# A change to a kernel

A Trainium2 kernel in raw Bass. Each change is traced through the code before it is run; then its result is given, and at the end why.

## The inputs

From the reference program:

~~~python
D_MODEL = 1024
BATCH = 1
SEQ = 512
DEPTH = 1
HEAD_DIM = 64
NSA_HEADS = 6
NSA_KV_HEADS = 2
NSA_GROUP = NSA_HEADS // NSA_KV_HEADS
CMP_BLOCK = 32
CMP_STRIDE = 16
CMP_HIDDEN = 256
SLC_BLOCK = 64
SLC_TOPN = 8
WIN = 512
NSA_QB = 64
FORCE_SCORE = 1e9
DIL_PAIRS = ((128, 1), (512, 4), (2048, 16))
DIL_HPG = 2
DIL_HEADS = DIL_HPG * len(DIL_PAIRS)
DIL_QB = 128
HG_HEADS = 4
HG_DIM = 64
HG_CHUNK = 64
LB_TINY = 1e-30
D_FF = 4 * D_MODEL
PLE_DIM = 256
EPS = 1e-6
NEG = -1e30
NSA_Q_W = NSA_HEADS * HEAD_DIM
NSA_KV_W = NSA_KV_HEADS * HEAD_DIM
DIL_W = DIL_HEADS * HEAD_DIM
HG_W = HG_HEADS * HG_DIM
IN_WIDTHS = (NSA_Q_W,) + (NSA_KV_W,) * 6 + (3 * NSA_HEADS,) + (DIL_W,) * 3 + (HG_W,) * 4
IN_TOTAL = sum(IN_WIDTHS)
MIX_W = NSA_Q_W + DIL_W + HG_W
kernel_name = 'hybrid_nsa_dilated_hgrn2_parallel'
_drawn_inputs = setup_inputs
def setup_inputs(seed: int = 0) -> dict:
    key = jax.random.key(seed)
    ks = jax.random.split(key, 18)
    f32 = jnp.float32
    def nrm(k, shape, fan_in):
        return jax.random.normal(k, shape, f32) * (fan_in ** -0.5)
    def gain(k, shape):
        return 1.0 + 0.05 * jax.random.normal(k, shape, f32)
    return {
        'x': jax.random.normal(ks[0], (BATCH, SEQ, D_MODEL), f32),
        'p': jax.random.normal(ks[1], (DEPTH, BATCH, SEQ, PLE_DIM), f32),
        'w_in': nrm(ks[2], (DEPTH, D_MODEL, IN_TOTAL), D_MODEL),
        'w_out': nrm(ks[3], (DEPTH, MIX_W, D_MODEL), MIX_W),
        'cmp_pos': 0.02 * jax.random.normal(ks[4], (DEPTH, 2, CMP_BLOCK, HEAD_DIM), f32),
        'cmp_w1': nrm(ks[5], (DEPTH, 2, CMP_BLOCK * HEAD_DIM, CMP_HIDDEN), CMP_BLOCK * HEAD_DIM),
        'cmp_w2': nrm(ks[6], (DEPTH, 2, CMP_HIDDEN, HEAD_DIM), CMP_HIDDEN),
        'hg_lb': 0.1 * jax.random.normal(ks[7], (DEPTH, HG_W), f32),
        'g_pre_mix': gain(ks[8], (DEPTH, D_MODEL)),
        'g_post_mix': gain(ks[9], (DEPTH, D_MODEL)),
        'g_pre_mlp': gain(ks[10], (DEPTH, D_MODEL)),
        'g_post_mlp': gain(ks[11], (DEPTH, D_MODEL)),
        'w_up': nrm(ks[12], (DEPTH, D_MODEL, D_FF), D_MODEL),
        'w_down': nrm(ks[13], (DEPTH, D_FF, D_MODEL), D_FF),
        'g_ple': gain(ks[14], (DEPTH, D_MODEL)),
        'w_ple_gate': nrm(ks[15], (DEPTH, D_MODEL, D_MODEL), D_MODEL),
        'w_ple_proj': nrm(ks[16], (DEPTH, PLE_DIM, D_MODEL), PLE_DIM),
    }
def setup_inputs(seed=0):
    import zlib
    import numpy as np
    out = dict(_drawn_inputs(seed))
    spreads = {}
    factors = {'cmp_pos': 6.727, 'g_ple': 23.925}
    for name, (base, spread) in spreads.items():
        noise = np.random.default_rng([zlib.crc32(name.encode()), seed]).standard_normal(out[name].shape)
        drawn = base * np.exp(spread * noise) if base else spread * noise
        out[name] = jnp.asarray(drawn.astype(out[name].dtype))
    for name, factor in factors.items():
        out[name] = (out[name] * factor).astype(out[name].dtype)
    return out
~~~

## The kernel

This version passes the check below. Parts that the changes do not touch are left out, as marked.

~~~python
import concourse.bass as bass
from concourse import mybir
from contextlib import ExitStack
import numpy as np
P = 128
SEQ, DM, DFF, PLE = 512, 1024, 4096, 256
TT = SEQ // P
KT = DM // P
HD = 64
NH, NKV, NG = 6, 2, 3
CB, CS, NC, NCP = 32, 16, 31, 32
CC = 4 * NC + 2
# ... lines 13 to 77 left out
def build(nc, xn, xt, wst, gpre, gvec, gpost, pos, w2, ctab, lmask, eye, out):
# ... lines 79 to 81 left out
    with ctx:
# ... lines 83 to 96 left out
        at = [0]
        def take(n):
            a = at[0]
            at[0] += n
            assert at[0] <= AW, at[0]
            return a
        def view(a, n):
            return arena[:, a:a + n]
        tab = view(take(TB_W), TB_W)
        aT = take(11 * SEQ)
        T = view(aT, 11 * SEQ).rearrange("p (j t) -> p j t", t=SEQ)
        Q0, KS, KW, DQ0, DK0 = 0, 3, 4, 5, 8
        V = view(take(5 * SEQ), 5 * SEQ).rearrange("p (v j e) -> p v j e", v=5, e=P)
        VS, VW, DV0 = 0, 1, 2
        HG = view(take(1024), 1024).rearrange("p (j t) -> p j t", j=2)
        gates = view(take(72), 72)
        small = view(take(272), 272)
        kcT = view(take(NCP), NCP)
        vcR = view(take(128), 128).rearrange("p (k e) -> p k e", k=NKV)
        w2s = view(take(256), 256).rearrange("p (b j e) -> p b j e", b=2, j=2)
        aX = take(9728)
        HQ = view(aX, 1024).rearrange("p (j t) -> p j t", j=2)
        HF = view(aX + 1024, 1024).rearrange("p (j t) -> p j t", j=2)
        HI = view(aX + 2048, 1024).rearrange("p (i c) -> p i c", i=TT)
        tA, tB, tC, tD = (view(aX + 3072 + 1024 * n, 1024) for n in range(4))
        AD = view(aX + 7168, 1024).rearrange("p (h n t) -> p h n t", h=2, t=HGC)
        KKT = tC.rearrange("p (i c) -> p i c", i=TT)
        ST = tC.rearrange("p (j c e) -> p j c e", j=2, c=8)
        DX = HF
        SQ, RS = tA.rearrange("p (j t) -> p j t", j=2), tC.rearrange("p (j t) -> p j t", j=2)
        PT = view(aX, 8192).rearrange("p (a k j t) -> p a k j t", a=2, k=NKV, j=TT)
        SR = view(aX + 8192, SRD * NKV * SEQ).rearrange("p (a n) -> p a n", a=SRD * NKV)
        halves = view(aX + 8192, 2 * NC)
        CSR = view(aX + 7168, 1024).rearrange("p (k t) -> p k t", k=NKV)
        PCT = HG.rearrange("p j t -> p (j t)").rearrange("p (k t) -> p k t", k=NKV)
        VN = HG.rearrange("p j t -> p (j t)").rearrange("p (t v e) -> p t v e", t=TT, v=2)
        DPT = view(aX, 4096).rearrange("p (h i n) -> p h i n", h=2, i=TT)
        XT = view(aX, 4096).rearrange("p (k t) -> p k t", t=SEQ)
        XN = view(aT, 4096).rearrange("p (i n) -> p i n", i=TT)
        all1 = view(aT + 4096, P)
        sqs = view(aX + 4096, 2048).rearrange("p (a n) -> p a n", a=2)
        diag0 = view(aX + 6144, 512).rearrange("p (t n) -> p t n", t=TT)
        aC = aT + DQ0 * SEQ
        KCV = view(aC, 1024).rearrange("p (b t) -> p b t", b=2)
        KD = view(aC + 1024, 1024).rearrange("p (b a u) -> p b a u", b=2, a=2)
        CTS = [u[:, :, :].rearrange("p a t -> p (a t)")[:, 0:16 * CC].rearrange("p (m c) -> p m c", c=CC)
               for u in (Uhi, Ulo)]
        CA = view(aC + 2048, 1024).rearrange("p (b k u) -> p b k u", b=2, k=NKV)
        def cmp_parts(b):
            for mh in range(2):
                yield (8 * mh, CA[:, b].rearrange("p k (m n) -> p m k n", m=8)[:, :, :, mh:mh + NC])
        def cmp_columns(b, m, s):
            return CTS[b][:, m:m + 8, 2 * NC * s:2 * NC * (s + 1)].rearrange("p m (k n) -> p m k n", k=NKV)
        GS = view(aC, 1024)
        CHN = view(aC + 1536, 512).rearrange("p (b j) -> p b j", b=2)
        CHS = view(aC + 2048, 248)
        PC = view(aC + 2048, 768)
        CHa = aC + 2816
        CH = view(CHa, 248).rearrange("p (b j n) -> p b j n", b=2, j=2)
        masks = view(take(7 * HGC), 7 * HGC).bitcast(i32).rearrange("p (l t) -> p l t", t=HGC)
        at[0] = max(at[0], aX + 8192 + SRD * NKV * SEQ)
        ones = view(take(P), P)
        PR = view(TB_NSA, 4096).rearrange("p (i n) -> p i n", i=TT)
        assert TB_NSA + 4096 <= TB_W
        at[0] = TB_W
        H = view(take(4096), 4096).rearrange("p (i n) -> p i n", i=TT)
        Y = view(take(4096), 4096).rearrange("p (i n) -> p i n", i=TT)
        EX = view(take(3072), 3072).rearrange("p (m j n) -> p m j n", m=3, j=2)
        aU = take(4096)
        aR = take(3 * PAN)
        U = view(aU, 4096).rearrange("p (k t) -> p k t", t=SEQ)
        TMP = view(0, 1024).rearrange("p (k t) -> p k t", k=4)
        ACC = {1: Y[:, 0:2, 0:512], 3: Y[:, 0:2, 512:1024], 2: Y[:, 2:4, 0:512], 6: Y[:, 2:4, 512:1024],
               4: EX[:, 0], 5: EX[:, 1], 7: EX[:, 2]}
        SLOT = [raw[:, 0, :], raw[:, 1, :]] + [view(aR + PAN * n, PAN) for n in range(3)]
        gain0 = view(aU, 1024)
        squares0 = view(aU + 2048, 2048).rearrange("p (a n) -> p a n", a=4)
        gain1 = view(0, 1024)
        LATE_AT = (2, 3, 4, 0)
        YG = view(aR, 4096).rearrange("p (i n) -> p i n", i=TT)
        squares = view(aR + 4096, 2048).rearrange("p (a n) -> p a n", a=4)
        Gsig = EX.rearrange("p m j n -> p (m j n)")[:, 0:2048].rearrange("p (a n) -> p a n", a=4)
        ident_s = sb("ident_s", [P, P], fp32)
        gpre_s = sb("gpre_s", [P, KT], fp32)
        gvec_s = sb("gvec_s", [P, 2, KT], fp32)
        pos_s = sb("pos_s", [P, 2, 16], fp32)
        st = sb("st", [P, 64], fp32)
        ident = ident_s[:, :]
        ss_a, bias_a, rs_y, rs_h, ss_h = (st[:, o:o + 8] for o in (0, 8, 16, 24, 48))
        eps, warm = st[:, 56:57], st[:, 57:58]
        rs_sq = st[:, 32:36]
        ntab = tab[:, TB_NSA:TB_NSA + NH * SEQ].rearrange("p (h n) -> p h n", h=NH)
        d0tab = tab[:, TB_D0:TB_D0 + 512].rearrange("p (h n) -> p h n", h=2)
        d12tab = tab[:, TB_D12:TB_D12 + 4 * D12W].rearrange("p (h g n) -> p h g n", h=2, g=2)
        ctb = tab[:, TB_CMP:TB_CMP + 768].rearrange("p (k n) -> p k n", k=NKV)
        rst = V[:, 4, :, :].rearrange("p j e -> p (j e)")
        R = tab[:, TB_RST:TB_RST + SEQ]
        mneg = small[:, 0:64]
        den = small[:, 64:128]
        rden = small[:, 128:192]
        cst = small[:, 192:216]
        csum = small[:, 216:240]
        dec = small[:, 240:256]
        blk = small[:, 256:272]
        raw_in = [sem("raw_in0"), sem("raw_in1")]
# ... lines 202 to 253 left out
        kd_done = sem("kd_done")
# ... lines 255 to 263 left out
        hg_mm = sem("hg_mm")
# ... lines 265 to 272 left out
        st_ev = sem("st_ev")
        ad_mm = sem("ad_mm")
# ... lines 275 to 334 left out
        def t_job(g, c, dst, scale=1.0):
            jobs.append((g, "T", c, P, None, dst, scale))
        def far_job(g, c, dst, scale=1.0):
            jobs.append((g, "F", c, P, None, dst, scale))
        def b_job(g, w, t, parts):
            jobs.append((g, "B", 0, w, t, parts, 1.0))
        def h_job(g, b):
            jobs.append((g, "H", 0, b, None, CHN[0:CC, b, :], 1.0))
        def q_job(g, c, j):
            t_job(g, c, T[:, Q0 + j, :], -HD ** -0.5)
        for j in range(2):
            t_job(0, j * P, HF[:, j, :])
        for j in range(2):
            t_job(1, j * P, HQ[:, j, :])
        for b in range(2):
            t_job(2, b * P, KCV[:, b, :])
        for t in range(TT):
            b_job(4, 402, t, [(0, 256, HI[:, t, :]), (256, P, V[:, VS, t, :]), (384, 18, gates[:, 18 * t:18 * t + 18])])
        for j in range(2):
            t_job(5, j * P, HG[:, j, :])
        q_job(6, 1024, 0)
        t_job(7, 1024, T[:, KS, :])
        q_job(8, 1024, 1)
        h_job(9, 0)
        q_job(9, 1024, 2)
        t_job(10, 1024, T[:, KW, :])
        jobs.append((11, "Q", 1024, P, None, T[:, DQ0, :], -HD ** -0.5))
        far_job(12, 1024, T[:, DQ0 + 1, :], -HD ** -0.5)
        h_job(13, 1)
        far_job(13, 1024, T[:, DQ0 + 2, :], -HD ** -0.5)
        BANK = (0, 1, 2, 3, 0, 1, 2, 3, 0, 1, 2, 3, 1, 2, 3, 0, 1, 2, 3, 1, 0, 2)
        for t in range(TT):
            jobs.append((14, "V", 0, 512, t, (V[:, VW:DV0 + 1, t, :], VN[:, t, :, :]), 1.0))
        for j in range(2):
            (far_job if j else t_job)(16, j * P, T[:, DK0 + j, :])
        far_job(G_PT, 0, T[:, DK0 + 2, :])
        panel_jobs = {g: [n for n, j in enumerate(jobs) if j[0] == g] for g in range(N_IN)}
        SPREAD = panel_jobs[14] + panel_jobs[16] + panel_jobs[17]
        H_JOB = [n for n, j in enumerate(jobs) if j[1] == "H"]
        H_PANELS = range(6, 14)
        NARROW = (*H_PANELS, G_PT)
        def job_bank(n):
            return PB[BANK[n]]
        def bank_free(n):
            return max([m for m in range(n) if BANK[m] == BANK[n]], default=None)
        def scaled(n):
            return jobs[n][1] in ("T", "Q", "F")
        def evac_of(n):
            count = sum(1 for m in range(n + 1) if scaled(m) == scaled(n))
            return (row_evac if scaled(n) else job_evac), count
        def last_scaled(n):
            return max(m for m in range(n) if scaled(m))
        def last_plain(n):
            return max(m for m in range(n) if not scaled(m))
        jobs_by = [sum(1 for j in jobs if j[0] <= g) for g in range(N_IN)]
        LEVEL_AT = {g: g - 2 for g in range(2, 9)}
        STATE = 7
        steps = [("scale0",), ("split", 1), ("norm0",)]
        for g in range(14):
            steps.append(("gemm", g))
            if g == 2:
                steps.append(("level_start",))
            if g == 2:
                steps.append(("split", g + 2))
            if g in LEVEL_AT:
                steps.append(("level_mm", LEVEL_AT[g]))
            if g == 8:
                steps.append(("state_turn",))
            if g == 9:
                steps.append(("state_mm",))
            if g == 10:
                steps.append(("hg_values",))
            if g == 0:
                steps.append(("decay_clip",))
                steps.append(("split", 2))
            if g == 3:
                steps.append(("cmp_im2col",))
            if g == 4:
                steps.append(("cmp_split",))
            if 0 < g < 13 and g != 2:
                steps.append(("split", g + 2))
            if g == 11:
                steps.append(("hg_norm",))
            if g == 0:
                steps.append(("decay",))
            if g in LEVEL_AT and LEVEL_AT[g] + 2 <= 6:
                steps.append(("level", LEVEL_AT[g] + 2))
            if g == 5:
                steps.append(("gates",))
            if g == 7:
                steps.append(("state_decay",))
        steps += [("hidden_gate",), ("nsa",)]
        PAIRS = (3, 14)
        def last_use(g):
            if g in PAIRS:
                return half_done, PAIRS.index(g) + 1
            if g < G_PT:
                return job_done, jobs_by[g]
            if g < G_OUT:
                return y_mm, 7
            if g < G_MLP:
                c = g - G_OUT
                return (half_done, 3 + c // 2) if c % 2 == 0 else (y_mm, 7 + 2 * c + 2)
            if g < G_GATE:
                c = g - G_MLP
                return ((dn_mm, 4), (dn_mm, 8), (f_mm, 8 * PAIRED + 6), (f_mm, 8 * PAIRED + 8))[c]
            c = g - G_GATE
            return (half_done, 5 + c // 2) if c % 2 == 0 else (gt_mm, 2 * c + 2)
        def level_pairs(lev):
            return tC if lev % 2 else tD
        def level_banks(lev):
            return (PB[4], PB[5]) if lev % 2 == 0 else (PB[6], PB[7])
        QUAD = ((0, 0), (1, 1), (0, 1), (1, 0))
        units = [(g, b, i) for g in range(NG) for b in range(2) for i in (3, 0, 2, 1)]
        NU, N_ROWS = len(units), NKV * len(units)
        NA = NU + TT
        TRB, OB, FB = (4, 5), 6, 7
        V_STEPS = (4,) * 8
        T_FROM = 8
        P_FROM = 21
        C_SCORES, C_TURN = 3, 11
        SPLIT_AT = {0: 15, 6: 16, 9: 17, 17: G_PLE}
        OUT_FIRST = (3, 0, 1, 2)
        HALVED = (1, 3, 4, 5, 15, 16, 17, G_PLE)
        PRODUCTS = ((3, 0), (3, 1), (0, 0), (0, 1), (1, 0), (1, 1), (2, 0))
        LATE = (2, 512)
        def products_at(u):
            return [u - P_FROM] if 0 <= u - P_FROM < len(PRODUCTS) else []
        def tile_of(u):
            return units[u][2] if u < NU else u - NU
        V_JOBS, T_JOBS = panel_jobs[14], panel_jobs[16] + panel_jobs[17]
        v_steps = [(n, k) for n in V_JOBS for k in range(KT)]
        fill_of = [v_steps[sum(V_STEPS[:u]):sum(V_STEPS[:u + 1])] for u in range(NU)]
        for m, n in enumerate(T_JOBS):
            for q in range(4):
                fill_of[T_FROM + 4 * m + q] = [(n, 2 * q), (n, 2 * q + 1)]
        def spread_ended(u):
            return [n for n, k in fill_of[u] if k == KT - 1] if u < NU else []
        def pieces(u):
            if NU + 2 <= u < NA:
                return [(5, 2 * (u - NU - 2)), (5, 2 * (u - NU - 2) + 1)]
            n = u - 6
            return [(n // TT, n % TT)] if 0 <= n < 5 * TT else []
        QB = PB[4:] + PB[:4]
        DOB = (0, 1, 2)
        ENDS = [(n % TT, slice(n // TT * 512, (n // TT + 1) * 512), QB[n][:, :]) for n in range(7)]
        ENDS += [(3, slice(512 + 256 * a, 768 + 256 * a), QB[(7, 0)[a]][:, 0:256]) for a in range(2)]
        ORDER = (3, 6, 2, 1, 5, 4, 7)
        SUMS = (6, 2, 1, 5, 7)
        uses = []
        for q in range(PAIRED):
            p = q - 1
            uses += [(q, "u0")] + [(p, 5)] * (q > 0) + [(q, "u1")] + [(p, 4)] * (q > 0) + [(q, "u2")]
            uses += [(p, 7)] * (q > 0) + [(q, "u3"), (q, 3), (q, 6), (q, 2), (q, 1)]
        uses += [(PAIRED, "u0"), (PAIRED - 1, 5), (PAIRED, "u1"), (PAIRED - 1, 4), (PAIRED - 1, 7)]
        USE = {key: n for n, key in enumerate(uses)}
        IN_HALVES = [(q, name) for q, name in uses if name in (6, 2, 1) or name == "u0" and q]
        M_AT = {(q, i): 7 * q + n for q in range(PAIRED) for n, i in enumerate(ORDER)}
        SLOTS = [dict(P=0, Q=2, R=3, S=1, T=4)]
        for q in range(PAIRED):
            a = SLOTS[q]
            SLOTS.append(dict(P=a["T"], Q=a["S"], R=a["Q"], S=a["R"], T=a["P"]))
# ... lines 497 to 539 left out
        def _(sp):
# ... lines 541 to 560 left out
            for g in range(2, G_OUT + 4):
# ... lines 562 to 568 left out
                if g == 4:
                    for b in range(2):
                        sp.wait_ge(kd_done, b + 1)
# ... lines 572 to 621 left out
        def _(pool):
# ... lines 623 to 640 left out
            for b in range(2):
                nc.gpsimd.tensor_copy(KD[:, b].rearrange("p a (m n) -> p a m n", m=8),
                                      KCV[:, b].rearrange("p (n m a) -> p a m n", m=8, a=2)).then_inc(kd_done, 1)
# ... lines 644 to 647 left out
        def _(act):
# ... lines 649 to 685 left out
            for step in steps:
# ... lines 687 to 721 left out
                    else:
                        hi(step[1])
                elif step[0] == "gemm":
                    if step[1] == 0:
                        act.wait_ge(r_mm, 1)
                        nc.scalar.activation(R, PB[4][:, :], ACT.Copy).then_inc(r_done, 1)
                    for n in panel_jobs[step[1]]:
                        _, kind, _, w, tiles, dst, scale = jobs[n]
                        if scaled(n):
                            continue
                        act.wait_ge(job_done, n + 1)
                        src = job_bank(n)[:, :]
                        if kind == "B":
                            for c, cw, part in dst:
                                ins = nc.scalar.activation(part, src[:, c:c + cw], ACT.Copy, scale=rs_h[:, tiles:tiles + 1])
                            ins.then_inc(job_evac, 1)
                            continue
                        nc.scalar.activation(dst, src[0:CC, 0:256], ACT.Copy).then_inc(job_evac, 1)
                elif step[0] == "decay":
                    act.wait_ge(hx, 1)
                    nc.scalar.activation(tB, tA, ACT.Exp, scale=-1.0).then_inc(hy, 1)
                    act.wait_ge(hx, 2)
                    link(nc.scalar.activation(tA, tA, ACT.Exp))
                    nc.scalar.activation(tA, tA, ACT.Ln, bias=1.0).then_inc(hy, 1)
                    act.wait_ge(hy, 1)
                    nc.scalar.activation(tD, tB, ACT.Ln, bias=1.0).then_inc(hy, 1)
                    act.wait_ge(hx, 3)
                    hf = HF.rearrange("p j t -> p (j t)")
                    nc.scalar.activation(hf, hf, ACT.Sigmoid, scale=-1.0).then_inc(hy, 1)
                elif step[0] == "level_start":
                    act.wait_ge(arg_done, 1)
                    nc.scalar.activation(tA, tA, ACT.Exp).then_inc(dec_done, 1)
                elif step[0] == "level":
                    act.wait_ge(arg_done, step[1])
                    nc.scalar.activation(tA, tA, ACT.Exp).then_inc(dec_done, 1)
                elif step[0] == "cmp_split":
                    act.wait_ge(small_in, 48)
                    for b in range(2):
                        act.wait_ge(cmp_in[b], 4 * 16)
                        for m, src in cmp_parts(b):
                            nc.scalar.activation(cmp_columns(b, m, 0), src, ACT.Copy).then_inc(ct_hi, 1)
                        nc.scalar.activation(CTS[b][:, :, 4 * NC], pos_s[:, b, :], ACT.Copy).then_inc(ct_hi, 1)
                elif step[0] == "state_decay":
                    act.wait_ge(arg_done, STATE)
                    nc.scalar.activation(tA, tA, ACT.Exp).then_inc(dec_done, 1)
                    nc.scalar.activation(tB, tB, ACT.Exp).then_inc(dec_done, 1)
                    nc.scalar.activation(dec, blk, ACT.Exp).then_inc(dec_done, 1)
                elif step[0] == "gates":
                    act.wait_ge(*evac_of(last_plain(jobs_by[5])))
                    act.wait_ge(*evac_of(last_scaled(jobs_by[5])))
                    act.wait_ge(ct_lo, 6)
                    nc.scalar.activation(gates, gates, ACT.Sigmoid).then_inc(gate_sig, 1)
                    nc.scalar.activation(GS, HG.rearrange("p j t -> p (j t)"), ACT.Sigmoid).then_inc(gate_sig, 1)
                elif step[0] == "hidden_gate":
                    act.wait_ge(chT_mm, 1)
                    nc.scalar.activation(CHS, PB[OB][:, 0:248], ACT.Sigmoid).then_inc(gate_sig, 1)
                elif step[0] == "state_turn":
                    for a in range(2):
                        act.wait_ge(kt_mm, a + 1)
                        nc.scalar.activation(KKT[:, 2 * a:2 * a + 2, :], PB[6 + a][:, :].rearrange("p (i c) -> p i c", i=2),
                                             ACT.Copy).then_inc(kt_ev, 1)
                    act.wait_ge(qk_done, STATE + 1)
                    for j in range(2):
                        nc.scalar.activation(DX[:, j, :].rearrange("p (e c) -> p e c", c=8),
                                             dec[:, 8 * j:8 * j + 8].unsqueeze(1).broadcast_to([P, HD, 8]),
                                             ACT.Copy).then_inc(dx_done, 1)
                elif step[0] == "state_mm":
                    act.wait_ge(ps_mm, 1)
                    for cp in range(2):
                        nc.scalar.activation(tA.rearrange("p (n a) -> p n a", a=2)[:, :, cp], PB[4 + cp][:, :],
                                             ACT.Copy).then_inc(ps_ev, 1)
                elif step[0] == "hg_values":
                    act.wait_ge(hg_mm, 7)
                    for j in range(2):
                        act.wait_ge(st_done, j + 1)
                        nc.scalar.activation(ST[:, j], tD[:, j * SEQ:(j + 1) * SEQ].rearrange("p (e c) -> p c e", c=8),
                                             ACT.Copy).then_inc(st_ev, 1)
                    act.wait_ge(hgo_mm, 1)
                    for cp in range(2):
                        nc.scalar.activation(tA.rearrange("p (n a u) -> p n a u", a=2, u=HGC)[:, :, cp, :],
                                             PB[4 + cp][:, :].rearrange("p (n u) -> p n u", u=HGC),
                                             ACT.Square).then_inc(hgo_sq, 1)
                elif step[0] == "hg_norm":
                    for j in range(2):
                        act.wait_ge(ms_mm, j + 1)
                        link(nc.scalar.activation(RS[:, j, :], PB[6 + j][:, :], ACT.Ln, bias=eps))
                    nc.scalar.activation(tC, tC, ACT.Exp, scale=-0.5).then_inc(rs_done, 1)
                elif step[0] == "nsa":
                    def t_copy(u):
                        i, a = tile_of(u), (u // TT) % 2
                        if u % TT == 0 and u >= 2 * TT:
                            act.wait_ge(pv_done, u // TT - 1)
                        if u >= NU:
                            lo_i = P if i == 0 else 0
                            for k in range(NKV):
                                act.wait_ge(t_mm, NKV * u + k + 1)
                                nc.scalar.activation(DPT[:, k, i, lo_i:512], PB[TRB[k]][:, lo_i:512], ACT.Copy).then_inc(t_ev, 1)
                            return
                        for k in range(NKV):
                            act.wait_ge(t_mm, NKV * u + k + 1)
                            nc.scalar.activation(PT[:, a, k, 0:i + 1, i * P:(i + 1) * P],
# ... lines 823 to 844 left out
                    for u in range(NA + 2):
# ... lines 846 to 880 left out
                        if u == 3:
                            for j in range(2):
                                act.wait_ge(oh_done, 1)
                                nc.scalar.activation(Uhi[:, 3 + j, :], tD[:, j * SEQ:(j + 1) * SEQ],
# ... lines 885 to 1059 left out
        def _(dve):
# ... lines 1061 to 1105 left out
                if count > 1:
                    dve.wait_ge(wsum, 5 * q + count - 1)
                elif q:
                    dve.wait_ge(use_lo, USE[q - 1, 7] + 1)
                else:
                    dve.wait_ge(lo_done, G_OUT + 4)
                if count in (3, 4):
                    dve.wait_ge(use_lo, USE[q, 3 if count == 3 else 2] + 1)
                V2.tensor_tensor(at_slot(q, into), at_slot(q, one), at_slot(q, other), op).then_inc(wsum, 1)
            def left_sum(q, i):
                n = 5 * q + SUMS.index(i)
                dve.wait_ge(f_sq, 8 * q + (4 if i == 6 else 8))
                if n:
                    dve.wait_ge(usum, n)
                if i == 6 and q:
                    dve.wait_ge(op_lo, 2 * M_AT[q - 1, 1] + 2)
                elif i in (1, 5):
                    dve.wait_ge(op_lo, 2 * M_AT[q, 6 if i == 1 else 3] + 2)
                into, one, other, op = {6: (TMP, (1, 0), (0, 0), ALU.subtract),
                                        2: (quarter_u(1, 0), (1, 0), (1, 1), ALU.add),
                                        1: (TMP, (0, 0), (1, 1), ALU.add),
                                        5: (quarter_u(0, 0), (0, 0), (0, 1), ALU.add),
                                        7: (quarter_u(0, 1), (0, 1), (1, 1), ALU.subtract)}[i]
                V2.tensor_tensor(into, quarter_u(*one), quarter_u(*other), op).then_inc(usum, 1)
            def left_low(q, i, h):
                dve.wait_ge(op_hi, 2 * M_AT[q, i] + h + 1)
                V2.tensor_tensor(piece(Ulo, q, i, h), M_LEFT[i][:, 2 * h:2 * h + 2, :],
                                 piece(Uhi, q, i, h).bitcast(fp32), ALU.subtract).then_inc(op_lo, 1)
            def accumulate(q, i):
                m = M_AT[q, i]
                dve.wait_ge(m_mm, m + 1)
                if q:
                    dve.wait_ge(m_acc, 2 * M_AT[q - 1, i] + 2)
                else:
                    dve.wait_ge(acc_zero, 2)
                for j in range(2):
                    V2.tensor_tensor(ACC[i][:, j, :], ACC[i][:, j, :], QB[4 + 2 * (m % 2) + j][:, :],
                                     ALU.add).then_inc(m_acc, 1)
            def level_args(lev):
                dve.wait_ge(hg_k, 1)
                if lev > 1:
                    dve.wait_ge(qk_done, lev - 1)
                L = LEVELS[lev - 1]
                tb = tB.rearrange("p (n a u) -> p n a u", a=2, u=L // 2)
                ta = tA.rearrange("p (n a u) -> p n a u", a=2, u=L // 2)
                mid = tb[:, :, 0, L // 2 - 1:L // 2].broadcast_to([P, 1024 // L, L // 2])
                V2.tensor_tensor(ta[:, :, 1, :], tb[:, :, 1, :], mid, ALU.subtract).then_inc(dve_seq, 1)
                V2.tensor_tensor(ta[:, :, 0, :], mid, tb[:, :, 0, :], ALU.subtract).then_inc(arg_done, 1)
                seq[0] += 1
            def level_products(lev):
                dve.wait_ge(dec_done, lev)
                if lev > 2:
                    dve.wait_ge(hg_mm, lev - 1)
                L = LEVELS[lev - 1]
                e, d, q, f = (v.rearrange("p (n a u) -> p n a u", a=2, u=L // 2) for v in (
                    level_pairs(lev), tA, HQ.rearrange("p j t -> p (j t)"), HF.rearrange("p j t -> p (j t)")))
                link(V2.tensor_tensor(e[:, :, 1, :], q[:, :, 1, :], d[:, :, 1, :], ALU.mult))
                V2.tensor_tensor(e[:, :, 0, :], f[:, :, 0, :], d[:, :, 0, :], ALU.mult).then_inc(qk_done, 1)
            def scale_rows(n, bank):
                _, kind, _, _, _, dst, scale = jobs[n]
                dve.wait_ge(job_done, n + 1)
                if kind == "T":
                    V2.scalar_tensor_tensor(out=dst, in0=bank[:, :], scalar=scale, in1=R, op0=ALU.mult,
                                            op1=ALU.mult).then_inc(row_evac, 1)
                    return
                if kind == "F":
                    V2.scalar_tensor_tensor(out=dst.rearrange("p (r u) -> p u r", r=DIL),
                                            in0=bank[:, :].rearrange("p (u r) -> p u r", r=DIL), scalar=scale,
                                            in1=R.rearrange("p (u r) -> p u r", r=DIL), op0=ALU.mult,
                                            op1=ALU.mult).then_inc(row_evac, 1)
                    return
                for i in range(TT):
                    c = slice(i * P, (i + 1) * P)
                    ins = V2.scalar_tensor_tensor(out=dst[:, c].rearrange("p (r u) -> p u r", u=32),
                                                  in0=bank[:, c].rearrange("p (u r) -> p u r", r=DIL), scalar=scale,
                                                  in1=R[:, c].rearrange("p (u r) -> p u r", r=DIL), op0=ALU.mult,
                                                  op1=ALU.mult)
                ins.then_inc(row_evac, 1)
            for step in steps:
                if step[0] == "gemm":
                    if step[1] == 0:
                        dve.wait_ge(r_done, 1)
                    if step[1] == 11:
                        dve.wait_ge(hg_gated, 1)
                    for n in panel_jobs[step[1]]:
                        if scaled(n) and step[1] != 1:
                            scale_rows(n, job_bank(n))
                elif step[0] == "norm0":
                    dve.wait_ge(eye_in, 16)
                    link(V2.memset(halves[96:P, :], 1.0))
                    V2.tensor_tensor(halves[0:4 * NC, :], ident_s[0:4 * NC, 0:2 * NC], ident_s[0:4 * NC, 2 * NC:4 * NC],
                                     ALU.add).then_inc(halves_set, 1)
                    for t in range(TT):
                        dve.wait_ge(x_rms, t + 1)
                        link(V2.reciprocal(rs_h[:, t:t + 1], rs_h[:, t:t + 1]))
                        V2.tensor_scalar(diag0[:, t, :], ident, rs_h[:, t:t + 1], None, ALU.mult).then_inc(x_diag, 1)
                elif step[0] == "scale0":
                    dve.wait_ge(gain_in, 16)
                    for k in range(KT):
                        if k in (0, 2):
                            c = slice(k * 256, k * 256 + 512)
                            dve.wait_ge(w_hi, k // 2 + 1)
                            V2.tensor_tensor(Wlo[:, 0, c], raw[:, 0, c], Whi[:, 0, c].bitcast(fp32),
# ... lines 1209 to 1227 left out
                elif step[0] == "decay":
# ... lines 1229 to 1231 left out
                    V2.tensor_scalar(tC, hf, X_SPLIT, None, ALU.is_lt).then_inc(hx, 1)
# ... lines 1233 to 1236 left out
                    link(V2.scalar_tensor_tensor(out=tA, in0=tA, scalar=LOG_TINY - X_SPLIT, in1=tC,
                                                 op0=ALU.add, op1=ALU.mult))
                    dve.wait_ge(hy, 3)
                    link(V2.tensor_tensor(tA, tA, tD, ALU.subtract))
# ... lines 1241 to 1252 left out
                elif step[0] == "level":
# ... lines 1254 to 1266 left out
                elif step[0] == "state_mm":
                    dve.wait_ge(ps_ev, 2)
                    dve.wait_ge(dx_done, 2)
                    for j in range(2):
                        s = slice(j * SEQ, (j + 1) * SEQ)
                        V2.tensor_tensor_scan(tD[:, s], DX[:, j, :], tA[:, s], 0.0, ALU.mult, ALU.add).then_inc(st_done, 1)
# ... lines 1273 to 1280 left out
                elif step[0] == "level_mm":
                    lev = step[1]
                    dve.wait_ge(hg_mm, lev + 1)
                    for h in range(2):
                        dve.wait_ge(*((z_done, 3) if lev == 0 else (hg_ev, 2 * (lev - 1) + h + 1)))
                        into, of = AD[:, h], level_banks(lev)[h][:, :].rearrange("p (n t) -> p n t", t=HGC)
                        where = masks[:, lev, :].unsqueeze(1).broadcast_to([P, 8, HGC])
                        if lev == 6:
# ... lines 1289 to 1310 left out
                elif step[0] == "nsa":
# ... lines 1312 to 1314 left out
                    def hg_out():
                        dve.wait_ge(rs_done, 1)
                        dve.wait_ge(hgo_ev, 2)
                        V2.tensor_tensor(tD, tB, tC, ALU.mult).then_inc(oh_done, 1)
                    def hg_lo():
                        for j in range(2):
                            dve.wait_ge(mix_hi, j + 1)
                            V2.tensor_tensor(Ulo[:, 3 + j, :], tD[:, j * SEQ:(j + 1) * SEQ], Uhi[:, 3 + j, :].bitcast(fp32),
# ... lines 1323 to 1653 left out
        def _(pe):
# ... lines 1655 to 1699 left out
            for step in steps:
# ... lines 1701 to 1768 left out
                elif step[0] == "level_mm":
                    lev = step[1]
                    if lev == 0:
                        pe.wait_ge(hg_k, 1)
                        pe.wait_ge(*evac_of(jobs_by[1] - 1))
                        Qs, Ks = HQ, HF
                    else:
                        pe.wait_ge(qk_done, lev)
                        Qs = Ks = level_pairs(lev).rearrange("p (j t) -> p j t", j=2)
                    if lev >= 2:
                        pe.wait_ge(hg_ev, 2 * (lev - 1))
                    for j in range(2):
                        for i in range(TT):
                            for h, cp in QUAD:
                                r, t = slice(h * HD, (h + 1) * HD), slice(i * P + cp * HGC, i * P + (cp + 1) * HGC)
                                last = mm(level_banks(lev)[h][cp * HGC:(cp + 1) * HGC, (j * TT + i) * HGC:(j * TT + i + 1) * HGC],
                                          Ks[r, j, t], Qs[r, j, t], start=True, stop=True)
                    last.then_inc(hg_mm, 1)
                elif step[0] == "state_turn":
                    pe.wait_ge(qk_done, STATE)
                    pe.wait_ge(hg_mm, 6)
                    pe.wait_ge(hg_ev, 2 * 6)
                    for i in range(TT):
                        for j in range(2):
                            o = (i % 2) * 256 + j * P
                            last = nc.tensor.transpose(PB[6 + i // 2][:, o:o + P], HF[:, j, i * P:(i + 1) * P], ident)
                        if i % 2:
                            last.then_inc(kt_mm, 1)
                elif step[0] == "state_mm":
                    pe.wait_ge(kt_ev, 2)
                    pe.wait_ge(hg_ev, 2 * 7)
                    pe.wait_ge(*evac_of(jobs_by[4] - 1))
                    for j in range(2):
                        for i in range(TT):
                            for cp, h in QUAD:
                                s = slice(cp * HGC, (cp + 1) * HGC)
                                bank = PB[4 + cp][h * HD:(h + 1) * HD, :].rearrange("p (j e n) -> p j e n", j=2, n=TT)
                                last = mm(bank[:, j, :, i], KKT[s, i, j * P + h * HD:j * P + (h + 1) * HD],
                                          HI[s, i, j * P + h * HD:j * P + (h + 1) * HD], start=True, stop=True)
                    last.then_inc(ps_mm, 1)
                elif step[0] == "hg_values":
                    pe.wait_ge(ps_ev, 2)
                    for j in range(2):
                        for i in range(TT):
                            for cp, h in QUAD:
                                s, c = slice(cp * HGC, (cp + 1) * HGC), slice(j * P + h * HD, j * P + (h + 1) * HD)
                                n = j * TT + i
                                last = mm(PB[4 + cp][h * HD:(h + 1) * HD, n * HGC:(n + 1) * HGC], HI[s, i, c], AD[s, h, n, :],
# ... lines 1817 to 1823 stand in the diff
                                d, n = slice(h * HD, (h + 1) * HD), j * TT + c // 2
                                last = mm(PB[4 + c % 2][d, n * HGC:(n + 1) * HGC], ST[d, j, c - 1, :],
                                          HQ[d, j, c * HGC:(c + 1) * HGC], start=False, stop=True, skip_group_check=True)
                    last.then_inc(hgo_mm, 1)
                elif step[0] == "hg_norm":
                    pe.wait_ge(hgo_sq, 2)
                    pe.wait_ge(z_done, 6)
                    for j in range(2):
                        mm(PB[6 + j][:, :], ones, SQ[:, j, :], start=True, stop=True).then_inc(ms_mm, 1)
                elif step[0] == "nsa":
                    def scores(u):
                        g, b, i = units[u]
                        if u < 2:
                            pe.wait_ge(*evac_of(last_plain(SPREAD[0] - 1 + u)))
                            pe.wait_ge(*evac_of(last_scaled(SPREAD[0] - 1 + u)))
                        if u >= 2:
                            pe.wait_ge(s_ev, NKV * (u - 1))
                        if u == C_SCORES + 1:
                            pe.wait_ge(cs_add, 2)
                        for k in range(NKV):
                            r = slice(k * HD, (k + 1) * HD)
                            mm(PB[2 * (u % 2) + k][:, 0:(i + 1) * P], T[r, Q0 + g, i * P:(i + 1) * P],
                               T[r, (KS, KW)[b], 0:(i + 1) * P], start=True, stop=True).then_inc(s_mm, 1)
                    def heads_of(u):
                        return [(hh, slice(hh * HD, (hh + 1) * HD), PB[2 * (u % 2) + hh]) for hh in range(2)]
                    def near_scores(u):
                        i = u - NU
                        q, a = slice(i * P, (i + 1) * P), P if i == 0 else 0
                        pe.wait_ge(s_ev, NKV * (u - 1))
                        if i == 0:
                            pe.wait_ge(*evac_of(last_plain(len(jobs))))
                            pe.wait_ge(*evac_of(last_scaled(len(jobs))))
                        for hh, p, bank in heads_of(u):
                            mm(bank[:, a:256], T[p, DQ0, q],
                               T[p, DK0, i * P + a - P:(i + 1) * P], start=True, stop=True)
                    def far_scores(u):
                        i = u - NU
                        for g in range(1, 3):
                            for r in range(DIL):
                                for hh, p, bank in heads_of(u):
                                    last = mm(bank[32 * r:32 * r + 32, 128 + g * P:256 + g * P],
                                              T[p, DQ0 + g, r * P + 32 * i:r * P + 32 * i + 32],
                                              T[p, DK0 + g, r * P:(r + 1) * P],
                                              start=True, stop=True)
                                    if g == 2 and r == DIL - 1:
                                        last.then_inc(s_mm, 1)
                    def product(n):
                        t, c = PRODUCTS[n][0], PRODUCTS[n][1] * 512
                        pe.wait_ge(lo_done, G_PLE + 1)
                        pe.wait_ge(*((y_ev, n) if n else evac_of(len(jobs) - 1)))
                        for k in range(2):
# ... lines 1875 to 2252 left out
def kernel(**inputs):
# ... lines 2254 to 2259 left out
    tiles = lambda v: v.reshape(-1, P).T
# ... lines 2261 to 2276 left out
    for name in arrays:
        arrays[name] = _np.ascontiguousarray(arrays[name])
        args.append(nc.dram_tensor(name, arrays[name].shape, _mybir.dt.from_np(arrays[name].dtype),
                                   kind="ExternalInput").ap())
    args.append(nc.dram_tensor("out", (SEQ, DM), _mybir.dt.float32, kind="ExternalOutput").ap())
# ... lines 2282 to 2284 left out
~~~

## The check

Each version is built for the chip and then run in the instruction-level simulator with its race detector on. The run must end, and the outputs must be finite and agree with the reference within bounds. A version can fail by a data race, a semaphore race, a deadlock, NaN or inf, wrong values, a read of memory that it has not written, or a refusal by the build. The simulator fills memory that was never written with NaN and refuses most reads of bytes that still belong to an earlier tile.

## Change 1, to the kernel above

~~~diff
--- before.py
+++ after.py
@@ -1817,7 +1817,6 @@
                                           start=(n == 0), stop=False, skip_group_check=True)
                     last.then_inc(ad_mm, 1)
                     pe.wait_ge(st_ev, 2)
-                    pe.wait_ge(ad_mm, 1)
                     for j in range(2):
                         for c in range(1, 8):
                             for h in range(2):
~~~

### Trace

1. There is one hunk, in the PE block's `hg_values` step. It removes `pe.wait_ge(ad_mm, 1)` between two rounds of matmuls into `PB[4]` and `PB[5]`. The increment `last.then_inc(ad_mm, 1)` and the wait `pe.wait_ge(st_ev, 2)` stay. No buffer, shape or index changes.

2. First round. With `HD` = 64, and 64 for `HGC` (512 columns hold 8 blocks), `QUAD` gives (cp, h) = (0,0), (1,1), (0,1), (1,0). The stationary operand is `HI[s, i, c]` and the moving one `AD[s, h, n, :]`, with s = rows 0-63 for cp 0 and 64-127 for cp 1. The output is `PB[4 + cp]`, partitions 64h to 64h+63, columns 64n to 64n+63.
   - n = 0: bank 4 gets row tile 0 for both h, and bank 5 gets row tile 64 for both h.
   - n = 4, a middle trip, gives the same pairing at columns 256-319.
   - n = 7 ends with cp 1, h 0: bank 5, rows 64-127, partitions 0-63, columns 448-511. That instruction carries the `ad_mm` increment.
   Each bank is tied to one row tile, so this round has no conflict between row tiles.

3. Second round. The output is `PB[4 + c % 2][d, n * HGC:(n + 1) * HGC]`, with operands `ST[d, j, c - 1, :]` and `HQ[d, j, ...]`; d = rows 64h to 64h+63.
   - j 0, c 1, h 0: bank 5, row tile 0, partitions 0-63, columns 0-63 (n = 0).
   - c 1, h 1: bank 5, row tile 64, partitions 64-127.
   - c 4: bank 4, n = 2, with h 1 on row tile 64, partitions 64-127.
   - j 1, c 7, h 1 is last: bank 5, n = 7, row tile 64.
   Within this round the two row tiles use different quadrants of a bank. The row tile is now chosen by h, where the first round chose it by cp.

4. Do both rounds put different row tiles into one bank and quadrant? Yes. The first round's last matmul writes bank 5, partitions 0-63, from row tile 64. The second round's first matmul writes those partitions of that bank from row tile 0. Bank 4, partitions 64-127, likewise goes from row tile 0 to row tile 64 at c = 2, h 1.

5. Does PE queue order settle it? The Trainium skill's TensorE page says matmuls start and complete in program order, but also that different row tiles run concurrently, a few ns apart. Its PSUM page says two TensorE writes from different row tiles of one tiling mode into one bank × quadrant raise `PSUM_COLLISION`, or give silently wrong sums, and leaves the synchronization to software. Disjoint columns do not help, since the unit is bank × quadrant. Queue order therefore does not close this step.

6. Does `pe.wait_ge(st_ev, 2)` imply that the first round has ended? `st_ev` comes from ACT's copies into `ST[:, j]`, after `act.wait_ge(hg_mm, 7)` and `act.wait_ge(st_done, j + 1)`. `st_done` comes from the DVE scans, after `ps_ev` 2 and `dx_done` 2. `ps_ev` comes from ACT reading `state_mm`'s banks after `ps_mm`, before the first round begins. Nothing in that chain waits on `ad_mm` or a first-round matmul. The scans and copies may well outlast 32 short matmuls, but that is timing, not an edge. The removed line was the only printed edge.

7. Do the other hazards stay closed? `ST` is read after `st_ev` 2, so its data is ready. `hgo_mm` still follows the last matmul, so ACT's `Square` still reads after it. Accumulation is unaffected as code: `start=(n == 0)` clears once per bank and half, and the later matmuls use `start=False`. No count elsewhere changes, because `ad_mm` still rises to 1 and loses only a waiter, so no deadlock arises from this.

8. Are such changes of row tile otherwise guarded? `level_mm` binds bank to h and rows to h. `state_mm` binds bank to cp and rows to cp, and enters after `pe.wait_ge(hg_ev, 2 * 7)`, which covers the level 6 use of banks 4 and 5. `state_mm` to `hg_values` keeps rows bound to cp, and also waits on `ps_ev`. The removed wait stood exactly where a bank changes row tile.

9. Forecast: the certain finding is an unordered pair of PE writes from row tiles 64 and 0 into bank 5, partitions 0-63, followed by the same in bank 4. It should be met first as a PSUM conflict under the race detector. A pass remains possible if the detector takes PE queue order as enough, or goes only by the moments that `st_ev` separates.

Verdict before the run: it fails with a data race (chance of passing: 22 in 100).

### Result

The version failed with a data race.

~~~text
PsumBankConflict: PSUM bank conflict (core 0): PE WRITE(bank5) and the earlier PE WRITE(bank5) both use PSUM bank 5, partitions 0-31, and nothing orders them: the earlier instruction is PE instruction #765 and engine PE is only synchronized with PE instructions through #701. PSUM collision: two Tensor Engine matmuls from different row tiles (stationary operands at SBUF partitions 64 and 0, tiling mode 64x64) write the same PSUM bank quadrant (partitions 0-63 and 0-63) without ordering. The PE array runs different row tiles of one tiling mode concurrently; on trn2 this is NRT error 1004 (PSUM_COLLISION) at 4 or more fp32 columns per matmul and silently wrong sums at 1-2 columns.
Prior Instruction I-3624 :  PE Matmult out=[dt.float32@bank5_set+448:[[512, 64], [1, 64]]] in=[dt.float32@arena_set+1770808:[[27304, 64], [1, 64]], dt.float32@arena_set+1766136:[[27304, 64], [1, 64]]] start_tensor_calc=False stop_tensor_calc=False tile_size=(64, 64) tile_position=(64, 0)  update:S[ad_mm]++1
Current Instruction I-3626 :  PE Matmult wait:S[st_ev]>=2 out=[dt.float32@bank5_set:[[512, 64], [1, 64]]] in=[dt.float32@arena_set+15800:[[27304, 64], [1, 64]], dt.float32@arena_set+20856:[[27304, 64], [1, 64]]] start_tensor_calc=False stop_tensor_calc=True tile_size=(64, 64) tile_position=(0, 0) 
~~~

## Trying a fix

Steps 4 and 6 found it: #765 (I-3624, `ad_mm`) and I-3626 share bank 5 from row tiles 64 and 0, and `st_ev` reaches PE knowing only #701. The repair must make `st_ev` follow `ad_mm`; ACT, its producer, can wait so PE's line stays out.

~~~diff
--- before.py
+++ after.py
@@ -793,4 +793,5 @@
                 elif step[0] == "hg_values":
                     act.wait_ge(hg_mm, 7)
+                    act.wait_ge(ad_mm, 1)
                     for j in range(2):
                         act.wait_ge(st_done, j + 1)
~~~

Both copies into `ST` now come after the increment of `ad_mm`, so `pe.wait_ge(st_ev, 2)` carries the end of the first round to PE and covers banks 4 and 5. PE reaches that increment after `ps_ev` 2, which ACT gives in an earlier step, so no cycle of waits appears. No count or buffer changes. The remaining risk is a left-out wait in PE's earlier steps, which is unlikely since ACT cannot leave `hg_values` before `hgo_mm`. Chance of passing: 94 in 100.

The patched version passed the check.

The run confirms that ACT's wait on `ad_mm`, passed on through `st_ev`, orders the two rounds, and that no deadlock follows, a doubt that rested on left-out PE waits; the patched version was not run on a chip. The patch cures the fault but adds more order than needed: both copies into `ST` now wait for the first round. The wait could stand after the first copy, since PE waits for `st_ev` 2. Nor must `st_ev` carry the order: PE's own wait on `ad_mm`, which the change removed, orders the two rounds without holding ACT's copies.

## Why change 1 failed

The rule that decides the case is in the message, and the Trainium skill's PSUM page agrees: two TensorE writes from different row tiles of one tiling mode into one bank and quadrant need an order that software supplies. Before the change PE's own wait on `ad_mm` supplied it.

A chip is exposed as well: the page reports error 1004 at four or more columns, and these matmuls have 64. Whether `st_ev` usually comes late enough to hide the overlap was not run.

The trace in hindsight. Step 4 decided it by naming the exact pair, and step 6 showed that no printed edge is left by following `st_ev` back to `ps_mm`. Both hold.

The result settles step 9's doubt: for these two matmuls, from different row tiles of one tiling mode into one bank and quadrant, the detector accepts neither PE queue order nor the moment of `st_ev` as an order. Step 8's remark that `hg_ev` at 14 covers level 6 rests on increments in left-out lines. The bank 4 pair of step 4 is not named by the message; it is likely the same fault, and the patched version orders it through the same `st_ev` wait.

To carry over. When a wait of PE on its own semaphore is removed, compare the stationary operand's start partition for each bank and quadrant before and after it. If the row tile changes there within one tiling mode, queue order is no substitute, and another semaphore counts only if its chain includes the earlier matmuls.
